# A change to a kernel

A Trainium2 kernel in Tile. Each change is traced through the code before it is run; then its result is given, and at the end why.

## The inputs

From the reference program:

~~~python
D_MODEL = 1024
BATCH = 1
SEQ = 512
DEPTH = 2
WINDOWS = (128, 512, 2048)
DILATIONS = (1, 4, 16)
N_GROUPS = 3
HEADS_PER_GROUP = 8
HEAD_DIM = 128
N_ATTN_HEADS = N_GROUPS * HEADS_PER_GROUP
ATTN_OUT_WIDTH = HEADS_PER_GROUP * HEAD_DIM
QKV_WIDTH = N_GROUPS * 3 * HEADS_PER_GROUP * HEAD_DIM
NUM_BUCKETS = 32
MAX_DISTANCE = 2048
LRU_WIDTH = D_MODEL
LRU_BLOCKS = 4
LRU_BLOCK_WIDTH = LRU_WIDTH // LRU_BLOCKS
LRU_CONV_WIDTH = 4
LRU_C = 8.0
D_FF = 3 * D_MODEL
FFN_CONV_WIDTH = 3
RMS_EPS = 1e-6
NEG_INF = -1e30
N_ATTN_LAYERS = (DEPTH + 1) // 2
N_LRU_LAYERS = DEPTH // 2
CHUNK = 64
Q_BLOCK = 128
N_MEM = 256
EPS = 1e-6
DA_HEADS = 4
DA_DIM = 64
DA_VDIM = 2 * DA_DIM
SB_HEADS = 4
SB_DIM = 64
MLA_HEADS = 4
MLA_NOPE = 64
MLA_ROPE = 32
MLA_V = 64
MLA_Q_RANK = 256
MLA_KV_RANK = 128
ROPE_THETA = 10000.0
MAX_DISTANCE_2 = 128
MEM_HEADS = 4
MEM_DIM = 64
D_FF_2 = 4 * D_MODEL
MIX_WIDTH = DA_HEADS * DA_VDIM + SB_HEADS * SB_DIM + MLA_HEADS * MLA_V
def setup_inputs(seed=0):
    out = dict(first_inputs(seed))
    for name, value in second_inputs(seed + 1).items():
        if name != "x":
            out[name + "_2"] = value
    return out
def setup_inputs(seed=0):
    import zlib
    import numpy as np
    out = dict(_drawn_inputs(seed))
    spreads = {}
    factors = {'lru_ga_b': 8.0,
     'lru_gx_b': 8.0,
     'rel_bias_2': 4.768,
     'mix_norm_g_2': 8.0,
     'da_q_norm_g_2': 8.0,
     'da_k_norm_g_2': 8.0,
     'da_lambda_2': 5.4,
     'da_subln_g_2': 8.0,
     'sb_out_g_2': 8.0,
     'mla_cq_norm_g_2': 8.0,
     'mla_ckv_norm_g_2': 8.0,
     'mla_q_norm_g_2': 8.0,
     'mla_k_norm_g_2': 8.0,
     'mla_out_g_2': 8.0,
     'memx_norm_g_2': 8.0,
     'mem_norm_g_2': 8.0,
     'mem_q_norm_g_2': 8.0,
     'mem_k_norm_g_2': 8.0,
     'ffn_norm_g_2': 6.582}
    for name, (base, spread) in spreads.items():
        noise = np.random.default_rng([zlib.crc32(name.encode()), seed]).standard_normal(out[name].shape)
        drawn = base * np.exp(spread * noise) if base else spread * noise
        out[name] = __import__('jax').numpy.asarray(drawn.astype(out[name].dtype))
    for name, factor in factors.items():
        out[name] = (out[name] * factor).astype(out[name].dtype)
    return out
~~~

## The kernel

This version passes the check below. Parts that the changes do not touch are left out, as marked.

~~~python
import math
from contextlib import ExitStack
import numpy as np
import concourse.bass as bass
import concourse.tile as tile
from concourse import mybir
from concourse.masks import make_identity
F32 = mybir.dt.float32
F32R = mybir.dt.float32r
I32 = mybir.dt.int32
AF = mybir.ActivationFunctionType
ALU = mybir.AluOpType
# ... lines 13 to 15 left out
S = 512
D = 1024
P = 128
NT = S // P
KD = D // P
NEG = -1e30
# ... lines 22 to 24 left out
def pipe(gens):
    live = []
    for g in gens:
        live.append(g)
        live = [x for x in live if next(x, 0) is None]
        yield
    while live:
        live = [x for x in live if next(x, 0) is None]
        yield
def chain(*gens):
    for g in gens:
        yield from g
def chain_list(*lists):
    return [g for l in lists for g in l]
def weave(*streams):
    live = list(streams)
    while live:
        live = [(g, n) for g, n in live if all([next(g, 0) is None for _ in range(n)])]
def halves(n, step):
    return [(i, min(n, i + step)) for i in range(0, n, step)]
class Net:
    def __init__(self, ctx, tc, a):
# ... lines 47 to 50 left out
        self.raws = pool("raws", 3)
        self.ws = pool("ws", 5)
        self.nrm = pool("nrm", 2)
# ... lines 54 to 56 left out
        self.ident = self.const.tile([P, P], F32, name="ident")
        make_identity(nc, self.ident)
        self.ones = self.const.tile([P, 1], F32, name="ones")
        nc.gpsimd.memset(self.ones, 1.0)
        self.x = self.const.tile([P, NT, D], F32, name="x")
        self.hT = self.const.tile([P, 2, KD, S], F32R, name="hT")
# ... lines 63 to 67 left out
        self.n = 0
        self.last_gelu = None
    def nm(self, s):
        self.n += 1
        return f"{s}_{self.n}"
    def bank(self):
# ... lines 74 to 92 stand in the diff
        mm(out, sh, ml, start=False, stop=False)
        mm(out, sl, mh, start=False, stop=last)
    def split_to(self, dst, src, hi=None):
        self.nc.scalar.copy(dst[:, 0], src)
        self.nc.vector.tensor_sub(dst[:, 1], src, dst[:, 0].bitcast(F32))
    def bcast_row(self, vec, n=D, tag="gb", pool=None):
        g = (pool or self.nrm).tile([P, n], F32, tag=tag, name=self.nm("gb"))
        self.nc.sync.dma_start(g, hbm(vec, 0, [[0, P], [1, n]]))
        return g
    def rsqrt(self, ss, scale, shape, tag):
        nc = self.nc
        t = self.tiny.tile([P, 4] + shape, F32, tag=tag, name=self.nm("rs"))
        v, y, nm, b = (t[:, i] for i in range(4))
        if shape[0] <= 1:
            nc.vector.tensor_scalar(v, ss, scale, EPS, op0=ALU.mult, op1=ALU.add)
            nc.gpsimd.tensor_tensor(y, v, self.mhalf[:, :shape[0]], op=ALU.pow)
        else:
            nc.scalar.activation(v, ss, AF.Ln, bias=self.eps, scale=scale)
            nc.vector.tensor_scalar(nm, ss, -0.5 * scale, -0.5 * EPS, op0=ALU.mult, op1=ALU.add)
# ... lines 112 to 114 left out
            nc.vector.scalar_tensor_tensor(y, b, 1.5, y, op0=ALU.add, op1=ALU.mult)
        return y
    def rms(self, src, n=D):
        nc = self.nc
        scr = self.nrm.tile([P, n], F32, tag="scr", name=self.nm("sq"), bufs=1)
        ss = self.tiny.tile([P, 1], F32, tag="ss", name=self.nm("ss"))
        nc.scalar.activation(scr, src, AF.Square, accum_out=ss)
        return self.rsqrt(ss, 1.0 / n, [1], "rs1")
    def to_T(self, src, dst, t):
        nc = self.nc
        for h in range(2):
            b = self.tbank()
            for j in range(4):
                k = 4 * h + j
                nc.tensor.transpose(b[:, j * P:(j + 1) * P], src[:, k * P:(k + 1) * P], self.ident)
            bv = b.rearrange("p (k c) -> p k c", k=4)
            self.split_to(dst[:, :, 4 * h:4 * h + 4, t * P:(t + 1) * P], bv)
    def prenorm(self, t, gb, dst=None, src=None):
        src = self.x[:, t] if src is None else src
        rstd = self.rms(src)
        xn = self.nrm.tile([P, D], F32, tag="xn", name=self.nm("xn"))
        self.nc.vector.scalar_tensor_tensor(xn, src, rstd, gb, op0=ALU.mult, op1=ALU.mult)
        yield
        yield
        self.to_T(xn, self.hT if dst is None else dst, t)
    def postnorm(self, y, t, gb):
        rstd = self.rms(y)
        self.nc.vector.scalar_tensor_tensor(y, y, rstd, gb, op0=ALU.mult, op1=ALU.mult)
        eng = self.nc.gpsimd if t < NT - 1 else self.nc.vector
        eng.tensor_add(self.x[:, t], self.x[:, t], y)
    def after(self, t):
        if self.next_g is None:
            self.nc.sync.dma_start(self.out[t * P:(t + 1) * P], self.x[:, t])
            return
        if self.next_gb is None:
            self.next_gb = self.bcast_row(self.next_g)
        yield from self.prenorm(t, self.next_gb)
    def up(self, out, w, cols=(0, S)):
        c0, c1 = cols
# ... lines 154 to 181 left out
    def toeplitz_view(self, scratch, L, h0, nh, c0, n):
        H = scratch.shape[1]
        return hbm(scratch, h0 * L + c0, [[H * L - 1, P], [L, nh], [1, n]])
    def attn(self, l):
        a, nc = self.a, self.nc
        Wq, Wo = a["attn_w_qkv"][0], a["attn_w_o"][0]
        SC = 128 ** -0.5
        hT = self.hT
        with ExitStack() as cx:
# ... lines 191 to 194 left out
            one = cx.enter_context(self.tc.tile_pool(name="at_c", bufs=1))
            sm = cx.enter_context(self.tc.tile_pool(name="at_s", bufs=2))
            scr = []
            LS = (383, 255, 255)
            def setup():
# ... lines 200 to 202 left out
                for g in range(3):
                    oh = self.nrm.tile([P, D], F32, tag="xn", name=self.nm("oh"))[:33, :LS[g]]
                    nc.sync.dma_start(oh, a[f"c_oh{g}"])
                    scr.append(self.dram.tile([P, 8, LS[g]], F32, name=f"tz{g}"))
                    self.toeplitz(lambda h, g=g: tb[:, g * 8 + h:g * 8 + h + 1], oh, LS[g], 8, scr[g],
                                  lambda: self.nrm.tile([P, D], F32, tag="scr", name=self.nm("fz"), bufs=1))
# ... lines 209 to 211 left out
            def qk_evac(dst, b, g, scale):
                src = b if g == 0 else b.rearrange("p (u r) -> p r u", r=4)
# ... lines 214 to 218 left out
            def proj(hp, g):
                base = g * 3072 + hp * 256
# ... lines 221 to 224 left out
                if hp == 0 and g == 0:
                    ws = [self.w_in(Wq, c) for _, c, _ in jobs]
                    bs = [self.bank() for _ in jobs]
# ... lines 228 to 258 left out
            def bias(hp):
# ... lines 260 to 262 left out
            def scores(hp, g):
# ... lines 264 to 266 left out
                for i in range(2):
                    h = 2 * hp + i
                    if g == 0:
                        p = self.nrm.tile([P, D], F32, tag=("xn", "gb")[i], name=self.nm("p0"))
                        bs = [self.bank(), self.bank()]
                        spans = [(0, 0, 1, 0, P), (1, 0, 2, P, 256), (2, 1, 2, 384, 256), (3, 1, 2, 640, 256)]
                        stat = ST[hp][0][:, i]
                    else:
                        p = p12.tile([P, S], F32, tag="p12", name=self.nm("p"))
                        bs = [self.bank()]
# ... lines 277 to 279 left out
                    nm = sm.tile([P, 4], F32, tag="nm", name=self.nm("nm"), bufs=4)
                    for t, bi, nk, o, n in spans:
                        bo = o - 384 * bi
                        k0 = (t + 1 - nk) * P
# ... lines 284 to 385 left out
    def ffn1(self, l, fill=None):
        a, nc = self.a, self.nc
        W1, W2 = a["ffn_w_up"][l], a["ffn_w_down"][l]
        NF, CH = 24, 4
        with ExitStack() as cx:
            acts = cx.enter_context(self.tc.tile_pool(name=f"ff1_{l}", bufs=8))
            tmp = cx.enter_context(self.tc.tile_pool(name=f"ff1t_{l}", bufs=3))
            one = cx.enter_context(self.tc.tile_pool(name=f"ff1c_{l}", bufs=1))
# ... lines 394 to 397 left out
            A = {}
# ... lines 399 to 405 left out
            def up_evac(f, bg, bv):
# ... lines 407 to 410 left out
                A[f] = acts.tile([P, 2, S], F32R, tag="act", name=self.nm("act"))
                self.split_to(A[f], g)
            def ups(fs, split=False):
                if split:
                    ws = [(self.w_in(W1, f * P), self.w_in(W1, (NF + f) * P)) for f in fs]
                    bs = [(self.bank(), self.bank()) for f in fs]
# ... lines 417 to 429 left out
            def down(c, first, last):
                def tail(t, h, b):
                    ys = yacc[:, t, h * 512:(h + 1) * 512]
                    if first:
                        nc.scalar.copy(ys, b)
                    else:
                        nc.vector.tensor_add(ys, ys, b)
                ks = list(range(c * CH, c * CH + CH))
# ... lines 438 to 489 left out
    def lru(self, l):
        a, nc = self.a, self.nc
        Win, Wo = a["lru_w_in"][0], a["lru_w_out"][0]
        with ExitStack() as cx:
            acts = cx.enter_context(self.tc.tile_pool(name="lru_a", bufs=8))
            xcs = cx.enter_context(self.tc.tile_pool(name="lru_x", bufs=4))
            tmp = cx.enter_context(self.tc.tile_pool(name="lru_t", bufs=2))
            one = cx.enter_context(self.tc.tile_pool(name="lru_c", bufs=1))
# ... lines 498 to 516 left out
            def xb(js, split=False):
                if split:
                    ws = [self.w_in(Win, j * P) for j in js]
                    bs = [self.bank() for j in js]
# ... lines 521 to 530 left out
            def gates(n):
# ... lines 532 to 534 left out
                for d in range(2):
                    j = 2 * n + d
                    th = []
                    for i in range(2):
# ... lines 539 to 543 left out
                        nc.scalar.activation(th[i], b, AF.Tanh, bias=hb[:, i, j:j + 1], scale=0.5)
# ... lines 545 to 547 left out
                    nc.scalar.activation(t, th[0], AF.Tanh, bias=c2, scale=c2)
                    nc.scalar.activation(y, th[0], AF.Exp, bias=c4, scale=c4)
                    nc.vector.tensor_scalar(t, t, -1.0, 0.0, op0=ALU.mult, op1=ALU.max)
                    nc.scalar.activation(y, y, AF.Copy, bias=0.5, scale=0.5)
                    nc.scalar.activation(dd, t, AF.Copy, bias=1.0)
                    nc.vector.tensor_mul(e, dd, y)
                    nc.vector.scalar_tensor_tensor(y, e, -2.0, y, op0=ALU.add, op1=ALU.mult)
                    nc.vector.tensor_mul(e, t, y)
                    nc.scalar.activation(e, e, AF.Copy, bias=1.0, scale=2.0)
                    nc.scalar.activation(t, t, AF.Sqrt)
                    bb = th[1]
                    nc.vector.scalar_tensor_tensor(bb, bb, 1.0, XC[j], op0=ALU.add, op1=ALU.mult)
                    nc.vector.tensor_mul(t, t, y)
                    nc.vector.tensor_mul(bb, bb, t)
                    nc.vector.tensor_tensor_scan(HS[:, j], e, bb, 0.0, op0=ALU.mult, op1=ALU.add)
            A = {}
            def gb(j):
                b = self.bank()
                self.up(b, self.w_in(Win, D + j * P))
                g = tmp.tile([P, S], F32, tag="g", name=self.nm("g"), bufs=2)
                nc.scalar.activation(g, b, AF.Gelu_apprx_tanh)
                nc.vector.scalar_tensor_tensor(g, HS[:, j], -1.0, g, op0=ALU.mult, op1=ALU.mult)
                A[j] = acts.tile([P, 2, S], F32R, tag="act", name=self.nm("gh"))
                self.split_to(A[j], g)
# ... lines 572 to 578 left out
            gb(0)
            gates(3)
            for j in range(1, 8):
                gb(j)
            yt = one.tile([P, NT, D], F32, name="lru_y", tag="hsy")
            self.out_proj(Wo, A, lambda t: yt[:, t], gpost)
    def out_proj(self, W, A, yt, gpost, mid=None):
        nc = self.nc
        def tail(t, h, b, last):
            ys = yt(t)[:, h * 512:(h + 1) * 512]
            if not last:
                nc.scalar.copy(ys, b)
            else:
                nc.vector.tensor_add(ys, ys, b)
        self.down(W, range(4), A, lambda *k: tail(*k, False))
        if mid is not None:
            mid()
        self.down_last(W, range(4, 8), A, lambda *k: tail(*k, True), lambda t: self.postnorm(yt(t), t, gpost))
    def setup2(self, pool):
        a, nc = self.a, self.nc
        L = 639
        self.da_scr = self.dram.tile([P, 8, L], F32, name="da_scr")
        tb = pool.tile([32, 8], F32, name="tb2")
        nc.sync.dma_start(tb, a["rel_bias_2"])
        oh = self.nrm.tile([P, D], F32, tag="xn", name=self.nm("oh"))[:32, :L]
# ... lines 604 to 614 stand in the diff
        nc.sync.dma_start(self.rope, a["c_rope"].rearrange("(t p) c f -> p t c f", p=P))
    def lnexp_tables(self):
        with ExitStack() as cx:
            if self.last_gelu is not None:
                cx.enter_context(self.tc.issue_after(self.last_gelu.ins))
            self.nc.scalar.preload_act_table_set("natural_log_exp_and_others")
        self.lnexp = True
    def small_cols(self, l):
        a, nc = self.a, self.nc
        rows = self.nrm.tile([P, D], F32, tag="xn", name=self.nm("rows"))[:10, :P]
# ... lines 625 to 628 left out
        for r, (v, m) in enumerate(vec):
            nc.sync.dma_start(rows[r:r + 1].rearrange("o (m c) -> o m c", m=m), hbm(v, 0, [[1, 1], [0, m], [1, P // m]]))
        b = self.tbank()
        nc.tensor.transpose(b[:, :10], rows, self.ident[:10, :10])
# ... lines 633 to 639 left out
        self.gc, self.g2 = c, g
        lp = self.nrm.tile([P, D], F32, tag="xn", name=self.nm("lp"))
# ... lines 642 to 649 left out
        nc.vector.tensor_scalar(sm[:, 5:6], sm[:, 4:5], -self.lam_init, None, op0=ALU.add)
        self.neglam = sm[:, 5:6]
    def head_rstd(self, src, nh, dh, tag):
        nc = self.nc
        sq = self.nrm.tile([P, D], F32, tag="scr", name=self.nm("hsq"), bufs=1)[:, :nh * dh].rearrange("p (h d) -> p h d", h=nh)
        ss = self.tiny.tile([P, nh], F32, tag=f"hss{nh}", name=self.nm("hss"))
        nc.scalar.activation(sq, src, AF.Square)
        nc.vector.reduce_sum(ss, sq, axis=AX.X)
        return self.rsqrt(ss, 1.0 / dh, [nh], f"hrs{nh}")
    def proj_tok(self, W, c0, width, consume):
        nk = 2 if width > 256 else 4
        ws = []
        def tok(t):
            if not ws:
                ws.extend(self.w_rows(W, k, nk, c0, width) for k in range(0, KD, nk))
            b = self.bank()
            for k in range(KD):
                w = ws[k // nk]
                self.mm3(b[:, :width], self.hT[:, 0, k, t * P:(t + 1) * P], self.hT[:, 1, k, t * P:(t + 1) * P],
                         w[:, 0, k % nk], w[:, 1, k % nk], k == 0, k == KD - 1)
            yield
            yield from consume(t, b)
        return [tok(t) for t in range(NT)]
    def exp_rows(self, p, stat, w):
        nm = self.tiny.tile([P, 1], F32, tag="nmax", name=self.nm("nmax"), bufs=8)
        self.nc.vector.tensor_scalar(nm, stat[:, 0:1], -1.0, None, op0=ALU.mult)
        self.nc.scalar.activation(p, p, AF.Exp, bias=nm, accum_out=stat[:, 1:2])
# ... lines 677 to 684 left out
    def o_scaled(self, b, nh, dh, c, pool, tag, bufs):
        nc = self.nc
        sq = self.nrm.tile([P, D], F32, tag="scr", name=self.nm("osq"), bufs=1)[:, :nh * dh].rearrange("p (h d) -> p h d", h=nh)
        ss = self.tiny.tile([P, 4], F32, tag="oss", name=self.nm("oss"))
        bv = b[:, :nh * dh].rearrange("p (h d) -> p h d", h=nh)
        nc.scalar.activation(sq, bv, AF.Square)
        nc.vector.reduce_sum(ss, sq, axis=AX.X)
        if c is not None:
            nc.vector.tensor_mul(ss, ss, c)
            nc.vector.tensor_mul(ss, ss, c)
        f = self.rsqrt(ss, 1.0 / dh, [4], "ors")
        if c is not None:
            nc.vector.tensor_mul(f, f, c)
        on = pool.tile([P, nh * dh], F32, tag=tag, name=self.nm("on"), bufs=bufs)
        nc.vector.tensor_mul(on.rearrange("p (h d) -> p h d", h=nh), bv, f[:, :, None].to_broadcast([P, nh, dh]))
        return on
    def y_write(self, on, nb, gcol, kb, i):
        nc = self.nc
        b = self.tbank()
        for j in range(nb):
            nc.tensor.transpose(b[:, j * P:(j + 1) * P], on[:, j * P:(j + 1) * P], self.ident)
        bv = b[:, :nb * P].rearrange("p (k c) -> p k c", k=nb)
        hi = self.hT[:, 0, kb:kb + nb, i * P:(i + 1) * P]
        nc.scalar.activation(hi, bv, AF.Copy, scale=gcol)
        nc.vector.scalar_tensor_tensor(self.hT[:, 1, kb:kb + nb, i * P:(i + 1) * P], bv, gcol, hi.bitcast(F32),
                                       op0=ALU.mult, op1=ALU.subtract)
    def mem_kv(self, l):
        a, nc = self.a, self.nc
        W = a["w_mem_kv_2"][l]
        gb = self.bcast_row(a["mem_norm_g_2"][l])
        mT = []
        def norm(t):
            m = self.raws.tile([P, D], F32, tag="raw", name=self.nm("mem"))
            nc.sync.dma_start(m, a["mem_2"][0, t * P:(t + 1) * P])
            mt = self.ws.tile([P, 2, KD, P], F32R, tag="w", name=self.nm("mT"))
            mT.append(mt)
            yield from self.prenorm(0, gb, dst=mt, src=m)
        yield from pipe(norm(t) for t in range(2))
        bs = [self.bank(), self.bank()]
        for k in range(0, KD, 2):
            w = self.w_rows(W, k, 2, 0)
            for t in range(2):
                for kk in range(2):
                    self.mm3(bs[t], mT[t][:, 0, k + kk], mT[t][:, 1, k + kk], w[:, 0, kk], w[:, 1, kk],
                             k + kk == 0, k + kk == KD - 1)
            yield
        for t in range(2):
            b = bs[t]
            kv = b[:, :256].rearrange("p (h d) -> p h d", h=4)
            r = self.head_rstd(kv, 4, 64, "m")
            kn = self.nrm.tile([P, D], F32, tag="xn", name=self.nm("kn"))[:, :256]
# ... lines 736 to 739 left out
            for j in range(2):
                nc.tensor.transpose(b2[:, j * P:(j + 1) * P], kn[:, j * P:(j + 1) * P], self.ident)
            nc.vector.tensor_copy(self.kTm[:, :, t * P:(t + 1) * P], b2[:, :256].rearrange("p (j c) -> p j c", j=2))
    def mix(self, l):
        a, nc = self.a, self.nc
        W, Wo = a["w_in_2"][l], a["w_out_2"][l]
        with ExitStack() as cx:
            one = cx.enter_context(self.tc.tile_pool(name=f"mx_c_{l}", bufs=1))
            b8 = cx.enter_context(self.tc.tile_pool(name=f"mx_b8_{l}", bufs=2))
            pTs = cx.enter_context(self.tc.tile_pool(name=f"mx_pt_{l}", bufs=3))
            ons = cx.enter_context(self.tc.tile_pool(name=f"mx_on_{l}", bufs=2))
            QS = one.tile([P, 2, 2, S], F32, name=self.nm("QS"), tag="QS")
            QZ = one.tile([P, 4, 2, S], F32, name=self.nm("QZ"), tag="b16")
            for q in (QZ, QS):
                nc.gpsimd.memset(q[64:128, :, 0], 0.0)
                nc.gpsimd.memset(q[0:64, :, 1], 0.0)
            gqk = one.tile([P, 2, 96], F32, name=self.nm("gqk"))
            weave((self.mem_kv(l), 1))
            self.small_cols(l)
            xd = self.dram.tile([S, D], F32, name=self.nm("xd"))
            for t in range(NT):
                nc.sync.dma_start(xd[t * P:(t + 1) * P], self.x[:, t])
            nc.sync.dma_start(gqk[:, 0], hbm(a["mla_q_norm_g_2"][l], 0, [[0, P], [1, 96]]))
            nc.sync.dma_start(gqk[:, 1], hbm(a["mla_k_norm_g_2"][l], 0, [[0, P], [1, 96]]))
# ... lines 764 to 773 stand in the diff
                qn = self.nrm.tile([P, D], F32, tag="xn", name=self.nm("qn"))[:, :512]
                nc.vector.tensor_mul(qn.rearrange("p (h d) -> p h d", d=64), bv, r[:, :, None].to_broadcast([P, 8, 64]))
                yield
                b2 = self.tbank()
                for h in range(4):
                    nc.tensor.transpose(b2[:, h * P:(h + 1) * P], qn[:, h * P:(h + 1) * P], self.ident)
                bt = b2.rearrange("p (h c) -> p h c", h=4)
                c = slice(t * P, (t + 1) * P)
                if q:
                    nc.scalar.activation(QZ[0:64, :, 0, c], bt[0:64], AF.Copy, scale=g2[0:64, 0:1])
                    nc.vector.tensor_scalar(QZ[64:128, :, 1, c], bt[64:128], g2[64:128, 0:1], None, op0=ALU.mult)
                else:
                    nc.scalar.copy(kT[:, :, c], bt)
            def v_evac(t, b):
                nc.scalar.copy(V[:, t], b)
                yield
            def sv_evac(t, b):
                nc.scalar.copy(VS[:, t], b[:, :256])
                nc.vector.tensor_copy(CQ[:, t], b[:, 256:])
                yield
            def ck_evac(t, b):
                nc.scalar.copy(CK[:, t], b[:, 32:192])
                yield
            def sb_proj(j):
                b = self.bank()
                self.up(b, self.w_in(W, 1536 + j * P))
                yield
                if j < 2:
                    nc.scalar.activation(QS[0:64, j, 0], b[0:64], AF.Copy, scale=0.125)
                    nc.vector.tensor_scalar(QS[64:128, j, 1], b[64:128], 0.125, None, op0=ALU.mult)
                else:
                    nc.scalar.copy(KS[:, j - 2], b)
# ... lines 806 to 809 left out
                for k in range(i + 1):
                    nc.tensor.matmul(o[:, oc:oc + dv], pT[:, k * P:(k + 1) * P], v(k), start=(k == 0), stop=(k == i))
            def da(i, h):
                w = (i + 1) * P
                if h == 0:
# ... lines 815 to 828 stand in the diff
                yield
                r = self.tiny.tile([P, 1], F32, tag="dar", name=self.nm("dar"))
                nc.vector.reciprocal(r, sc[:, h, 1, 1:2])
                nc.vector.scalar_tensor_tensor(r, r, sc[:, h, 0, 1:2], self.neglam, op0=ALU.mult, op1=ALU.mult)
                nc.vector.scalar_tensor_tensor(p[:, 0, :w], p[:, 1, :w], r, p[:, 0, :w], op0=ALU.mult, op1=ALU.add)
                yield from pv(o, h * P, p[:, 0], i, lambda k: V[:, k, h * P:(h + 1) * P], P)
                if h == 3:
                    yield
# ... lines 837 to 846 stand in the diff
                    O["s", i] = self.bank()
# ... lines 848 to 873 stand in the diff
                sq = self.nrm.tile([P, D], F32, tag="scr", name=self.nm("csq"), bufs=1)
                nc.scalar.activation(sq[:, :256], CQ[:, t], AF.Square, accum_out=ss[:, 0:1])
                nc.scalar.activation(sq[:, :128], CK[:, t, :128], AF.Square, accum_out=ss[:, 1:2])
                nc.scalar.activation(sq[:, :32], CK[:, t, 128:], AF.Square, accum_out=ss[:, 2:3])
                nc.vector.tensor_scalar(ss[:, 0:1], ss[:, 0:1], 0.5, None, op0=ALU.mult)
                r = self.rsqrt(ss[:, 0:2], 1.0 / 128, [2], "crs")
                nc.vector.tensor_scalar(xn[:, :256], CQ[:, t], r[:, 0:1], None, op0=ALU.mult)
                nc.vector.tensor_scalar(xn[:, 256:384], CK[:, t, :128], r[:, 1:2], None, op0=ALU.mult)
                yield
                b2 = self.tbank()
                cT = self.nrm.tile([P, 2, 4, P], F32R, tag="gb", name=self.nm("cT"))
                for j in range(3):
                    nc.tensor.transpose(b2[:, j * P:(j + 1) * P], xn[:, j * P:(j + 1) * P], self.ident)
                for j in range(3):
                    bj = b2[:, j * P:(j + 1) * P]
                    nc.scalar.activation(cT[:, 0, j], bj, AF.Copy, scale=gc[:, 5 + j:6 + j])
                    nc.vector.scalar_tensor_tensor(cT[:, 1, j], bj, gc[:, 5 + j:6 + j], cT[:, 0, j].bitcast(F32),
                                                   op0=ALU.mult, op1=ALU.subtract)
                yield
                bq, bk = self.bank(), self.bank()
                for k in range(2):
                    self.mm3(bq[:, :384], cT[:, 0, k], cT[:, 1, k], wq[:, 0, k], wq[:, 1, k], k == 0, k == 1)
                self.mm3(bk, cT[:, 0, 2], cT[:, 1, 2], wk[:, 0, 0], wk[:, 1, 0], True, True)
# ... lines 897 to 900 left out
                sq = self.nrm.tile([P, D], F32, tag="scr", name=self.nm("msq"), bufs=1)
# ... lines 902 to 907 left out
                nc.vector.tensor_scalar(s2[:, 4:8], s2[:, 4:8], ss[:, 2:3], None, op0=ALU.add)
                r2 = self.rsqrt(s2, 1.0 / 96, [8], "mrs")
                nc.vector.tensor_mul(MQ[:, t], bqv, r2[:, 0:4, None].to_broadcast([P, 4, 96]))
                nc.vector.tensor_mul(MK[:, t, :, :64], bkv[:, :, :64], r2[:, 4:8, None].to_broadcast([P, 4, 64]))
                nc.vector.tensor_mul(MK[:, t, :, 64:], CK[:, t, None, 128:].to_broadcast([P, 4, 32]),
                                     r2[:, 4:8, None].to_broadcast([P, 4, 32]))
                nc.scalar.copy(MV[:, t], bkv[:, :, 64:])
            MT = {}
            def mla_rope(i):
                x = (MQ, MK)[i]
                for t in range(NT):
                    nc.vector.tensor_mul(x[:, t], x[:, t], gqk[:, i, None].to_broadcast([P, 4, 96]))
                cs = [self.rope[:, :, None, j].to_broadcast([P, NT, 4, 16]) for j in range(2)]
                T = self.nrm.tile([P, D], F32, tag="xn", name=self.nm("rp")).rearrange(
                    "p (n t h f) -> p n t h f", n=4, t=NT, h=4)
                x1, x2 = x[:, :, :, 64:80], x[:, :, :, 80:96]
                v = nc.vector
                v.tensor_mul(T[:, 0], x1, cs[0])
                v.tensor_mul(T[:, 1], x2, cs[1])
                v.tensor_mul(T[:, 2], x2, cs[0])
# ... lines 928 to 934 stand in the diff
                    for t in range(NT):
                        nc.tensor.transpose(b[:96, t * P:(t + 1) * P], x[:, t, h], self.ident)
                    if i == 0:
                        nc.scalar.activation(MT[i][:96, h], b[:96], AF.Copy, scale=96 ** -0.5)
                    else:
                        nc.vector.tensor_copy(MT[i][:96, h], b[:96])
                    yield
            def mla(i, h):
                w = (i + 1) * P
                if h == 0:
                    O["m", i] = self.bank()
                    SC["m", i] = self.tiny.tile([P, 4, 2], F32, tag="mst", name=self.nm("mst"))
                o, sc = O["m", i], SC["m", i]
                b = self.bank()
                nc.tensor.matmul(b[:, :w], MT[0][:96, h, i * P:(i + 1) * P], MT[1][:96, h, :w], start=True, stop=True)
                p = self.nrm.tile([P, D], F32, tag=("gb", "xn")[h % 2], name=self.nm("mp"))
                nc.vector.tensor_tensor_reduce(out=p[:, :w], in0=b[:, :w], in1=self.cmask[:, 512 - w:],
                                               op0=ALU.add, op1=ALU.max, scale=1.0, scalar=-3e38,
                                               accum_out=sc[:, h, 0:1])
                self.exp_rows(p[:, :w], sc[:, h], w)
                yield
                yield from pv(o, h * 64, p, i, lambda k: MV[:, k, h], 64)
                if h == 3:
                    yield
                    c = self.tiny.tile([P, 4], F32, tag="mc", name=self.nm("mc"))
                    nc.vector.reciprocal(c, sc[:, :, 1])
# ... lines 961 to 1024 stand in the diff
        self.next_g, self.next_gb = self.gains[1], None
        QZ = [b_qz[:, i * 512:(i + 1) * 512].rearrange("p (j m c) -> p j m c", j=2, m=2) for i in range(2)]
        for q in QZ:
            nc.gpsimd.memset(q[64:128, :, 0], 0.0)
            nc.gpsimd.memset(q[0:64, :, 1], 0.0)
        oTs = [b_o[:, i * 512:(i + 1) * 512].rearrange("p (w j c) -> p w j c", w=2, j=2) for i in range(2)]
        wo = []
        def consume(t, b):
            if not wo:
                wo.extend(self.w_rows(Wo, 0, 2, h * 512) for h in range(2))
# ... lines 1035 to 1040 left out
            for j in range(2):
                nc.tensor.transpose(b2[:, j * P:(j + 1) * P], qn[:, j * P:(j + 1) * P], self.ident)
            bt = b2[:, :256].rearrange("p (j c) -> p j c", j=2)
            qz = QZ[t % 2]
            nc.scalar.activation(qz[0:64, :, 0], bt[0:64], AF.Copy, scale=self.g2[0:64, 1:2])
            nc.vector.tensor_scalar(qz[64:128, :, 1], bt[64:128], self.g2[64:128, 1:2], None, op0=ALU.mult)
# ... lines 1047 to 1049 left out
            bs = [self.bank(), self.bank()]
            for h in range(4):
                nc.tensor.matmul(bs[h // 2][:, (h % 2) * 256:(h % 2) * 256 + 256], qz[:, h // 2, h % 2],
                                 self.kTm[:, h // 2], start=True, stop=True)
            for j in range(2):
                nc.vector.reduce_max(sc[:, 0, 2 * j:2 * j + 2], bs[j].rearrange("p (h k) -> p h k", h=2), axis=AX.X)
            nc.vector.tensor_scalar(sc[:, 0], sc[:, 0], -1.0, None, op0=ALU.mult)
            for h in range(4):
                nc.scalar.activation(p[:, h], bs[h // 2][:, (h % 2) * 256:(h % 2) * 256 + 256], AF.Exp,
                                     bias=sc[:, 0, h:h + 1], accum_out=sc[:, 1, h:h + 1])
            yield
            o = self.bank()
            for j in range(2):
                b3 = self.tbank()
                for i in range(4):
                    nc.tensor.transpose(b3[:, i * P:(i + 1) * P],
                                        p[:, 2 * j + i // 2, (i % 2) * P:(i % 2 + 1) * P], self.ident)
# ... lines 1067 to 1076 left out
            on = b_n[:, 256:512]
            nc.vector.tensor_mul(on.rearrange("p (h d) -> p h d", h=4), o[:, :256].rearrange("p (h d) -> p h d", h=4),
# ... lines 1079 to 1081 left out
            for j in range(2):
                nc.tensor.transpose(b4[:, j * P:(j + 1) * P], on[:, j * P:(j + 1) * P], self.ident)
# ... lines 1084 to 1094 left out
    def ffn2(self, l):
        a, nc = self.a, self.nc
        W1, W2 = a["w_ff1_2"][l], a["w_ff2_2"][l]
        NF, CH = 32, 4
        with self.tc.tile_pool(name=f"ff2_{l}", bufs=8) as acts, \
                self.tc.tile_pool(name=f"ff2t_{l}", bufs=3) as tmp, self.tc.tile_pool(name=f"ff2w_{l}", bufs=2) as ws2:
            A = {}
            def up_evac(f, b):
# ... lines 1103 to 1105 left out
                A[f] = acts.tile([P, 2, S], F32R, tag="act", name=self.nm("act"))
                self.split_to(A[f], r)
            def ups(fs, split=False):
                if split:
                    ws = [self.w_in(W1, f * P) for f in fs]
                    bs = [self.bank() for f in fs]
# ... lines 1112 to 1122 left out
            def down(c, first, last):
                def tail(t, h, b):
                    xs = self.x[:, t, h * 512:(h + 1) * 512]
                    nc.vector.tensor_add(xs, xs, b)
                ks = list(range(c * CH, c * CH + CH))
# ... lines 1128 to 1139 left out
    def down_gen(self, W, ks, A, tail):
        for h in range(2):
            bs = [self.bank() for t in range(NT)]
            for i, k in enumerate(ks):
                if i % 2 == 0:
                    w = self.w_rows(W, k, 2, h * 512)
                for t in range(NT):
                    self.mm3(bs[t], A[k][:, 0, t * P:(t + 1) * P], A[k][:, 1, t * P:(t + 1) * P],
                             w[:, 0, i % 2], w[:, 1, i % 2], i == 0, i == len(ks) - 1)
                yield
            for t in range(NT):
                tail(t, h, bs[t])
    def down(self, W, ks, A, tail):
        weave((self.down_gen(W, ks, A, tail), 1))
    def down_last(self, W, ks, A, tail, post=None, pool=None):
        ws = [[self.w_rows(W, k, 2, h * 512, pool=pool if h else None) for k in ks[::2]] for h in range(2)]
        def tok(t):
            bs = []
# ... lines 1158 to 1170 left out
        weave((pipe(tok(t) for t in range(NT)), 1))
# ... lines 1172 to 1177 left out
        net.next_g, net.next_gb = a[gains[stages[0]]][layer[stages[0]]], None
        for t in range(NT):
            tc.nc.sync.dma_start(net.x[:, t], a["x"][0, t * P:(t + 1) * P])
        weave((pipe(net.after(t) for t in range(NT)), 1))
# ... lines 1182 to 1244 left out
_OUTS = [((1, S, D), 'float32')]
def kernel(**inputs):
# ... lines 1247 to 1255 left out
    shape, dtype = _OUTS[0]
# ... lines 1257 to 1261 left out
~~~

## The check

Each version is built for the chip and then run in the instruction-level simulator with its race detector on. The run must end, and the outputs must be finite and agree with the reference within bounds. A version can fail by a data race, a semaphore race, a deadlock, NaN or inf, wrong values, a read of memory that it has not written, or a refusal by the build. The simulator fills memory that was never written with NaN and refuses most reads of bytes that still belong to an earlier tile. Tile gives a tile its slot at its first write; tiles of one tag take their slots in the order in which the code first writes them, while other ready work may be reordered; a deadlock over slots is found when the kernel is built.

## Change 1, to the kernel above

~~~diff
--- before.py
+++ after.py
@@ -74,19 +74,19 @@
         return self.ps.tile([P, 512], F32, tag="acc", name=self.nm("acc"), bufs=6)
     def tbank(self):
         return self.ps.tile([P, 512], F32, tag="tr", name=self.nm("tr"), bufs=2)
-    def weight(self, src, shape, pool=None):
+    def weight(self, src, shape, pool=None, tag="w"):
         nc = self.nc
         a, b = shape
         raw = self.raws.tile([P, a, b], F32, tag="raw", name=self.nm("raw"), padded_shape=[P, 1024 // b, b])
         nc.sync.dma_start(raw, src)
-        w = (pool or self.ws).tile([P, 2, a, b], F32R, tag="w", name=self.nm("w"), padded_shape=[P, 2, 1024 // b, b])
+        w = (pool or self.ws).tile([P, 2, a, b], F32R, tag=tag, name=self.nm("w"), padded_shape=[P, 2, 1024 // b, b])
         nc.scalar.copy(w[:, 0], raw)
         nc.vector.tensor_sub(w[:, 1], raw, w[:, 0].bitcast(F32))
         return w
     def w_in(self, W, c0, width=P):
         return self.weight(W[:, c0:c0 + width].rearrange("(k p) c -> p k c", p=P), (W.shape[0] // P, width))
-    def w_rows(self, W, k0, nk, c0, width=512, pool=None):
-        return self.weight(W[k0 * P:(k0 + nk) * P, c0:c0 + width].rearrange("(k p) c -> p k c", p=P), (nk, width), pool)
+    def w_rows(self, W, k0, nk, c0, width=512, **k):
+        return self.weight(W[k0 * P:(k0 + nk) * P, c0:c0 + width].rearrange("(k p) c -> p k c", p=P), (nk, width), **k)
     def mm3(self, out, sh, sl, mh, ml, first, last):
         mm = self.nc.tensor.matmul
         mm(out, sh, mh, start=first, stop=False)
@@ -604,11 +604,11 @@
         nc.sync.dma_start(oh, a["c_ohda"])
         self.toeplitz(lambda h: tb[:, h:h + 1], oh, L, 8, self.da_scr,
                       lambda: self.nrm.tile([P, D], F32, tag="scr", name=self.nm("fz"), bufs=1))
-        self.smask = pool.tile([P, 512], F32, name="smask")
+        self.smask = pool.tile([P, P], F32, name="smask")
         self.cmask = pool.tile([P, 512], F32, name="cmask")
         nc.gpsimd.memset(self.smask, 0.0)
         nc.gpsimd.memset(self.cmask, 0.0)
-        nc.gpsimd.affine_select(out=self.smask[:, 384:], in_=self.smask[:, 384:], pattern=[[-1, P]], base=-1,
+        nc.gpsimd.affine_select(out=self.smask, in_=self.smask, pattern=[[-1, P]], base=-1,
                                 channel_multiplier=1, compare_op=ALU.is_ge, fill=NEG)
         nc.gpsimd.memset(self.cmask[0:64, 448:], NEG)
         self.rope = pool.tile([P, NT, 2, 16], F32, name="rope")
@@ -764,10 +764,15 @@
             gc, g2 = self.gc, self.g2
             kT = b8.tile([P, 4, S], F32, tag="b8", name=self.nm("kT"))
             V = b8.tile([P, NT, 512], F32, tag="b8", name=self.nm("V"))
-            KS = one.tile([P, 2, S], F32, name=self.nm("KS"), tag="KS")
-            VS = one.tile([P, NT, 256], F32, name=self.nm("VS"), tag="VS")
+            KV = one.tile([P, 2048], F32, name=self.nm("KV"), tag="KV")
+            KS = KV[:, :1024].rearrange("p (j c) -> p j c", j=2)
+            VS = KV[:, 1024:].rearrange("p (t c) -> p t c", t=NT)
             CQ = one.tile([P, NT, 256], F32, name=self.nm("CQ"), tag="CQ")
             CK = one.tile([P, NT, 160], F32, name=self.nm("CK"), tag="CK")
+            MV = CQ.rearrange("p t (h d) -> p t h d", h=4)
+            xf = self.x.rearrange("p t d -> p (t d)")
+            MQ = xf[:, :1536].rearrange("p (t h d) -> p t h d", t=NT, h=4)
+            MK = xf[:, 1536:3072].rearrange("p (t h d) -> p t h d", t=NT, h=4)
             def da_norm(t, b, q):
                 bv = b.rearrange("p (h d) -> p h d", d=64)
                 r = self.head_rstd(bv, 8, 64, "d")
@@ -815,14 +820,13 @@
                     O["d", i] = self.bank()
                     SC["d", i] = self.tiny.tile([P, 4, 2, 2], F32, tag="dast", name=self.nm("dast"))
                 o, sc = O["d", i], SC["d", i]
-                bias = self.nrm.tile([P, D], F32, tag="gb", name=self.nm("bd")).rearrange("p (m k) -> p m k", m=2)
-                nc.sync.dma_start(bias[:, :, 512 - w:], self.toeplitz_view(self.da_scr, 639, 2 * h, 2, 127 + 512 - w, w))
-                nc.gpsimd.memset(bias[0:64, :, 448:], NEG)
-                p = self.x[:, (4 * i + h) % NT].rearrange("p (m k) -> p m k", m=2)
+                p = self.nrm.tile([P, D], F32, tag=("xn", "gb")[h % 2], name=self.nm("bd")).rearrange("p (m k) -> p m k", m=2)
+                nc.sync.dma_start(p[:, :, :w], self.toeplitz_view(self.da_scr, 639, 2 * h, 2, 127 + 512 - w, w))
+                nc.gpsimd.memset(p[0:64, :, w - 64:w], NEG)
                 for m in range(2):
                     b = self.bank()
                     nc.tensor.matmul(b[:, :w], QZ[:, h, m, i * P:(i + 1) * P], kT[:, h, :w], start=True, stop=True)
-                    nc.vector.tensor_tensor_reduce(out=p[:, m, :w], in0=b[:, :w], in1=bias[:, m, 512 - w:],
+                    nc.vector.tensor_tensor_reduce(out=p[:, m, :w], in0=b[:, :w], in1=p[:, m, :w],
                                                    op0=ALU.add, op1=ALU.max, scale=1.0, scalar=-3e38,
                                                    accum_out=sc[:, h, m, 0:1])
                     self.exp_rows(p[:, m, :w], sc[:, h, m], w)
@@ -837,10 +841,10 @@
                     c = self.tiny.tile([P, 4], F32, tag="dac", name=self.nm("dac"))
                     nc.vector.reciprocal(c, sc[:, :, 0, 1])
                     on = self.o_scaled(o, 4, P, c, ons, "onda", 3)
-                    writes.append(lambda: self.y_write(on, 4, g2[:, 2:3], 0, i))
-                    if done:
-                        yield
-                        flush()
+                    yield
+                    self.y_write(on, 4, g2[:, 2:3], 0, i)
+                    yield
+                    yield from out_last(i)
             def sb(i, h):
                 w = (i + 1) * P
                 if h == 0:
@@ -848,26 +852,26 @@
                 o = O["s", i]
                 j, m = divmod(h, 2)
                 b = self.bank()
-                nc.tensor.matmul(b[:, :w], QS[:, j, m, i * P:(i + 1) * P], KS[:, j, :w], start=True, stop=True)
+                nc.tensor.matmul(b[:, :w], QS[:, j, m, i * P:(i + 1) * P], KS[:, j, :w], start=True, stop=False,
+                                 skip_group_check=True)
                 z = self.nrm.tile([P, D], F32, tag=("xn", "gb")[h % 2], name=self.nm("z")).rearrange("p (m k) -> p m k", m=2)
                 zm, e = z[:, 0, :w], z[:, 1, :w]
-                nc.vector.tensor_add(zm, b[:, :w], self.smask[:, 512 - w:])
-                nc.scalar.activation(e, zm, AF.Abs)
+                nc.tensor.matmul(b[:, w - P:w], self.ident, self.smask, start=False, stop=True, skip_group_check=True)
+                nc.scalar.activation(e, b[:, :w], AF.Abs)
                 nc.scalar.activation(e, e, AF.Exp, scale=-1.0)
                 nc.scalar.activation(e, e, AF.Ln, bias=1.0)
                 yield
-                nc.vector.scalar_tensor_tensor(e, zm, 0.0, e, op0=ALU.max, op1=ALU.add)
+                nc.vector.scalar_tensor_tensor(e, b[:, :w], 0.0, e, op0=ALU.max, op1=ALU.add)
                 rev = e[:, ::-1]
                 nc.vector.tensor_tensor_scan(rev, self.ones.to_broadcast([P, w]), rev, 0.0, op0=ALU.mult, op1=ALU.add)
-                nc.vector.tensor_sub(zm, zm, e)
+                nc.vector.tensor_sub(zm, b[:, :w], e)
                 nc.scalar.activation(zm, zm, AF.Exp)
                 yield
                 yield from pv(o, h * 64, zm, i, lambda k: VS[:, k, h * 64:(h + 1) * 64], 64)
                 if h == 3:
                     yield
-                    on = self.o_scaled(o, 4, 64, None, ons, "onsb", 2)
-                    yield
-                    self.y_write(on, 2, gc[:, 3:4], 4, i)
+                    on = self.o_scaled(o, 4, 64, None, ons, "onsb", 4)
+                    writes.append(lambda: self.y_write(on, 2, gc[:, 3:4], 4, i))
             def mla_up(t):
                 xn = self.nrm.tile([P, D], F32, tag="xn", name=self.nm("cn"))
                 ss = self.tiny.tile([P, 3], F32, tag="css", name=self.nm("css"))
@@ -928,7 +932,7 @@
                 v.tensor_mul(T[:, 3], x1, cs[1])
                 v.tensor_sub(x1, T[:, 0], T[:, 1])
                 v.tensor_add(x2, T[:, 2], T[:, 3])
-                MT[i] = b8.tile([P, 4, S], F32, tag="b8", name=self.nm("mT"))
+                MT[i] = one.tile([P, 4, S], F32, tag=("QS", "KV")[i], name=self.nm("mT"))
                 yield
                 for h in range(4):
                     b = self.tbank()
@@ -961,64 +965,64 @@
                     on = self.o_scaled(o, 4, 64, c, ons, "onml", 2)
                     yield
                     self.y_write(on, 2, gc[:, 4:5], 6, i)
-                    yield
-                    yield from out_last(i)
+                    done.append(i)
             done, writes = [], []
             def flush():
-                while writes:
-                    writes.pop(0)()
-            def finish():
-                done.append(1)
-                flush()
-                yield
+                for f in writes:
+                    f()
+                    yield
             units = [(i, h) for i in range(NT) for h in range(4)]
+            back = [(i, h) for i in (3, 2, 1, 0) for h in range(4)]
+            self.tc.print_pool_usage_by_space('SB') if False else None
+            weave((pipe(chain_list(self.proj_tok(W, 2048, 512, sv_evac), self.proj_tok(W, 2528, 192, ck_evac),
+                                   [sb_proj(j) for j in range(4)])), 1))
+            wq = self.weight(a["w_mla_uq_2"][l].rearrange("(k p) c -> p k c", p=P), (2, 384))
+            wk = self.weight(a["w_mla_ukv_2"][l].rearrange("(k p) c -> p k c", p=P), (1, 512))
             weave((pipe(chain_list(self.proj_tok(W, 0, 512, lambda t, b: da_norm(t, b, True)),
-                                   self.proj_tok(W, 512, 512, lambda t, b: da_norm(t, b, False)))), 1))
-            weave((pipe(da(i, h) for i, h in units), 1),
-                  (chain(pipe(chain_list(self.proj_tok(W, 1024, 512, v_evac), [sb_proj(j) for j in range(4)],
-                                         self.proj_tok(W, 2048, 512, sv_evac),
-                                         self.proj_tok(W, 2528, 192, ck_evac))), finish()), 2))
+                                   self.proj_tok(W, 512, 512, lambda t, b: da_norm(t, b, False)),
+                                   self.proj_tok(W, 1024, 512, v_evac))), 1),
+                  (chain(pipe(sb(i, h) for i, h in units), pipe(mla_up(t) for t in range(NT)),
+                         mla_rope(0), mla_rope(1)), 3))
             for t in range(NT):
                 nc.sync.dma_start(self.x[:, t], xd[t * P:(t + 1) * P])
-            M3 = one.tile([P, 4 * S * 2], F32, name=self.nm("M3"), tag="b16")
-            MQ = M3[:, :1536].rearrange("p (t h d) -> p t h d", t=NT, h=4)
-            MK = M3[:, 1536:3072].rearrange("p (t h d) -> p t h d", t=NT, h=4)
-            MV = M3[:, 3072:].rearrange("p (t h d) -> p t h d", t=NT, h=4)
-            wq = self.weight(a["w_mla_uq_2"][l].rearrange("(k p) c -> p k c", p=P), (2, 384))
-            wk = self.weight(a["w_mla_ukv_2"][l].rearrange("(k p) c -> p k c", p=P), (1, 512))
             A = {k: self.hT[:, :, k] for k in range(KD)}
             def tail(t, h, b):
                 xs = self.x[:, t, h * 512:(h + 1) * 512]
                 nc.vector.tensor_add(xs, xs, b)
-            weave((pipe(sb(i, h) for i, h in units), 1),
-                  (chain(pipe(mla_up(t) for t in range(NT)), mla_rope(0), mla_rope(1),
-                         self.down_gen(Wo, range(0, 4), A, tail)), 1))
-            wl, part = [], []
+            def part(ks, t, h, ws):
+                b = self.bank()
+                for i, k in enumerate(ks):
+                    w = ws[i // 2]
+                    self.mm3(b, A[k][:, 0, t * P:(t + 1) * P], A[k][:, 1, t * P:(t + 1) * P],
+                             w[:, 0, i % 2], w[:, 1, i % 2], i == 0, i == len(ks) - 1)
+                return b
+            def out_mid():
+                for h in range(2):
+                    ws = [self.w_rows(Wo, k, 2, h * 512) for k in (4, 6)]
+                    while len(done) < NT:
+                        yield
+                    for t in (3, 2, 1, 0):
+                        b = part(range(4, 8), t, h, ws)
+                        yield
+                        tail(t, h, b)
+                wl.extend([self.w_rows(Wo, k, 2, 0) for k in (0, 2)])
+                for i, tag in enumerate(("QS", "KV")):
+                    wl.append(self.w_rows(Wo, 2 * i, 2, 512, pool=one, tag=tag))
+                self.next_gb = self.bcast_row(self.next_g, tag="CQ", pool=one)
+            wl = []
             def out_last(t):
-                assert part
-                if not wl:
-                    wl.extend(self.w_rows(Wo, 6, 2, h * 512) for h in range(2))
-                bs = []
-                for h in range(2):
-                    b = self.bank()
-                    bs.append(b)
-                    for i in range(2):
-                        k = 6 + i
-                        self.mm3(b, A[k][:, 0, t * P:(t + 1) * P], A[k][:, 1, t * P:(t + 1) * P],
-                                 wl[h][:, 0, i], wl[h][:, 1, i], i == 0, i == 1)
+                assert wl
+                bs = [part(range(4), t, h, wl[2 * h:2 * h + 2]) for h in range(2)]
                 yield
                 for h in range(2):
                     tail(t, h, bs[h])
                 yield from self.after(t)
-                ready.append(t)
-            def mark():
-                part.append(1)
-                yield
-            ready = []
+            weave((chain(flush(), pipe(chain_list([mla(i, h) for i, h in units], [da(i, h) for i, h in back]))), 1),
+                  (out_mid(), 2))
             al = lambda t, n, dt=F32: one.tile([P, n], dt, tag=t, name=self.nm("al"))
-            weave((pipe(mla(i, h) for i, h in units), 1),
-                  (chain(self.down_gen(Wo, range(4, 6), A, tail), mark()), 1))
-            self.memory(l, al("QS", 2048), al("KS", 1024), al("VS", 1024, F32R), al("CQ", 1024), al("CK", 640))
+            b16 = al("b16", 4096)
+            b8s = [b8.tile([P, 2048], d, tag="b8", name=self.nm("al")) for d in (F32, F32R)]
+            self.memory(l, b8s[0], b16[:, :1024], b8s[1], b16[:, 1024:2048], b16[:, 2048:3072])
     def memory(self, l, b_p, b_qz, b_o, b_t, b_n):
         a, nc = self.a, self.nc
         W, Wo = a["w_mem_q_2"][l], a["w_mem_o_2"][l]
~~~

### Trace

1. The diff in order.
 - `weight` and `w_rows` take `tag` and keywords.
 - `smask` shrinks to [P, P].
 - `KS` and `VS` become views of `KV`. `MV` aliases `CQ`, and `MQ`/`MK` alias `self.x`.
 - `da` builds its scores in an `nrm` tile ("xn"/"gb") that first holds the bias. It then calls `y_write` and `out_last`.
 - `sb` adds its mask by a second matmul and holds its PSUM bank until `zm`. Its `y_write` is deferred, with "onsb" at 4 buffers.
 - `MT` goes to tags "QS" and "KV".
 - The weaves are reordered: `wq`/`wk` come early, the q/k/v projections run beside `sb`, `mla_up` and `mla_rope`, and `out_mid`/`out_last` are new. The aliases for `memory` come from "b16" and "b8".

2. `weight`/`w_rows`: `down_last` passes `pool=` by keyword, and `proj_tok` passes `width` as the fifth positional argument. Both still bind. The padded shape for "QS"/"KV" is 2*2*512 = 2048 floats, which equals the 2048 of `QS` and of `KV`. Closed.

3. Mask by matmul: `self.ident` as stationary operand gives ident.T @ smask = smask in columns w-P to w. The first matmul has `start=True` over :w, so the second adds. The keep condition is p - c - 1 >= 0, as before. A row of -1e30 gives Exp 0, Ln 0, e 0 and zm exp 0, all finite. VectorE takes one PSUM input per instruction, which the Trainium skill allows. Closed.

4. `da`: the DMA fills `p[:, :, :w]` from the same view as before. The memset covers w-64 to w, the former columns 448 to 512 once shifted by 512-w. `in1` and `out` are the same elements. Closed.

5. Aliases: `mla_up(t)` reads `CQ[:, t]` before `MV[:, t]` is written over the same 256 columns. x is stored in `xd` before `MQ`/`MK` are written, and reloaded after `mla_rope`. `MT` claims "QS"/"KV" after the chained `sb` pipe has been issued. Each order is a tracked dependency.

6. Is `assert wl` met? Let `mla(3,3)` start at step s and `pv` have n yields. `done.append` comes at step s+3+n, and `out_mid` then needs 9 calls at 2 a step, ending at s+7+n. `da(3,3)` enters `out_last` at s+8+n. The margin is one step. Closed, if `pv` yields equally for both; part of `pv` is left out.

7. Tag "w" in the second weave. `self.ws = pool("ws", 5)` gives five slots. `wq` and `wk` are allocated before the weave and are read only by `mla_up(0..3)`. `proj_tok(W, 0, 512, ...)` has width 512, so nk = 2 and it makes four tiles, w1 to w4. Live: 2 + 4 = 6 against 5. So `wq`, `wk`, w1, w2 and w3 take the slots, and w4 waits. The question is whether one of the five can be released without w4.

8. Releasing w1 needs the k = 0, 1 matmuls of tok(0) to tok(3), each into its own "acc" bank. Ready matmuls may move ahead, so tok(1..3) could use w1 first if tok(3) gets a bank. There are 6 "acc" banks, first written in code order. The weave runs one step of the projections, then three calls of the `sb` pipe.
 - Step 1: tok0's bank; `sb` units 0, 1, 2 (calls 1 to 3).
 - Step 2: tok0's `da_norm` (a "scr" tile, then `qn` in "xn"); tok1's bank; units 3, 4, 5 (calls 4 to 6).
 - Step 3: tok0's `tbank`; tok1's `da_norm`; tok2's bank; units 6, 7, 8 (calls 7 to 9).
 - Step 4: tok3's bank.

9. tok0's bank is complete only after k = 6, 7, which need w4. Therefore tok0's "scr" tile, its `qn` and its "tr" tile are not written while w4 waits. Tiles of a tag are first written in code order, so later "xn", "scr" and "tr" tiles wait behind them.
 - Unit 4 (h = 0) and unit 6 (h = 2) use "xn" for `z`, after `qn` in code. `Abs` has to write `e` in `z`, so b4 and b6 get their matmuls but cannot be drained.
 - O["s",0] is read by `o_scaled` of unit 3. That call comes at call 8 or later even with one yield in `pv`, and its "scr" tile follows tok0's "scr" tile of step 2. It stays held.

10. Bank count before tok3: tok0, tok1 and tok2 (all unfinished without w4), O["s",0], b4, b6. That is 6 of 6. The banks of units 0 to 3 and 5 drain. tok3's bank comes later in code than b6, so it has none to take and w1 cannot be released. O["s",1] points the same way: its first write needs unit 4's transposes, whose "tr" tile stands behind tok0's.

11. The other exit is releasing `wq`/`wk`. `mla_up` starts with `xn` in tag "xn" and follows all sixteen `sb` units in the chain. Its "xn" tile stands behind `qn`, which needs w4. The cycle is w4 → slot → `mla_up(3)` or tok3's matmul → tiles behind tok0's → tok0 → w4.

12. Could weights of the first weave alter the count? They are all read in that weave and can be released, as can the `mT` tiles of `mem_kv`. They free slots, but five remains the total. In the old order `wq`/`wk` came after the projections, and `down_gen` followed `mla_up`, so the six did not meet.

13. Remaining places: `out_mid` takes "QS", "KV" and "CQ" only after all `mla` blocks. `after` overwrites `hT` columns t after both reads of those columns. "onsb" adds 2048 bytes and `smask` saves 1536; the total cannot be formed.

14. Weighing: no fault was found in values or dependencies. The "w" tag needs six live tiles from five slots, and both ways to free one wait on the blocked tile. This follows from the ordering by tag, on every schedule. The forecast is that building the kernel finds a deadlock over slots.

Verdict before the run: it deadlocks (chance of passing: 5 in 100).

### Result

The version deadlocked.

~~~text
DeadlockException: Deadlock detected!
Tile al_2184_14807 (needed by I-14810, InstMemset from kernel.py::1032) is waiting for a slot of tag 'b16' of pool 'mx_c_0' (bufs=1); all of that tag's slots are held by QZ_1546_11769.
Tile gb_2062_14310 (needed by I-14311, InstDMACopy from kernel.py::100) is waiting for a slot of tag 'CQ' of pool 'mx_c_0' (bufs=1); all of that tag's slots are held by CQ_1597_11993.
Tile w_1642_12390 (needed by I-12391, InstTensorCopy from kernel.py::83) is waiting for a slot of tag 'w' of pool 'ws' (bufs=5); all of that tag's slots are held by w_1632_12365, w_1634_12370, w_1636_12375, w_1638_12380, w_1640_12385.
Tile raw_1725_12796 (needed by I-12797, InstDMACopy from kernel.py::81) is waiting for a slot of tag 'raw' of pool 'raws' (bufs=3); all of that tag's slots are held by raw_1641_12388, raw_1721_12786, raw_1723_12791.
If the tiles on a line above must be live at the same time, raise bufs= for their tag or give some of them another tag.
  line 1262, in kernel: with tile.TileContext(nc) as tc:
~~~

## Trying a fix

Step 7 found it. The "w" line names w_1642 (w4) waiting for `ws`'s five slots, held by w_1632 (`wq`), w_1634 (`wk`) and w_1636, w_1638, w_1640 (w1 to w3). The "raw", "CQ" and "b16" lines queue behind this. One of the six tiles needs another tag.

~~~diff
--- before.py
+++ after.py
@@ -978,10 +978,10 @@
                                    [sb_proj(j) for j in range(4)])), 1))
             wq = self.weight(a["w_mla_uq_2"][l].rearrange("(k p) c -> p k c", p=P), (2, 384))
-            wk = self.weight(a["w_mla_ukv_2"][l].rearrange("(k p) c -> p k c", p=P), (1, 512))
+            wk = self.weight(a["w_mla_ukv_2"][l].rearrange("(k p) c -> p k c", p=P), (1, 512), pool=b8, tag="b8")
             weave((pipe(chain_list(self.proj_tok(W, 0, 512, lambda t, b: da_norm(t, b, True)),
                                    self.proj_tok(W, 512, 512, lambda t, b: da_norm(t, b, False)),
                                    self.proj_tok(W, 1024, 512, v_evac))), 1),
                   (chain(pipe(sb(i, h) for i, h in units), pipe(mla_up(t) for t in range(NT)),
-                         mla_rope(0), mla_rope(1)), 3))
+                         mla_rope(0), mla_rope(1)), 4))
             for t in range(NT):
                 nc.sync.dma_start(self.x[:, t], xd[t * P:(t + 1) * P])
~~~

`wq` and four projection tiles fill five "w" slots. `wk`, padded to 2048 floats, fits a "b8" slot without new space; `kT` takes the other. `V` then needs `mla_up(3)` finished. `V` is first written in step 10, after 36 calls at rate 4; `mla_up(3)` ends near call 25 plus `pv`'s yields, against 27 calls at rate 3. The risks are left-out yields and a hidden fault in the last weave. Chance of passing: 72 in 100.

The patched version passed the check.

The run confirms that moving `wk` to "b8" and raising the rate to 4 ends the deadlock, and that the space and left-out yields sufficed in the check; it was not run on a chip. The patch cures the fault. It adds one wait: `V`'s first write now waits for `wk`'s last read, the matmuls into `bk` in `mla_up(3)`, and not for all of `mla_up(3)` as the try says. Rate 4 was not run apart from the move, so its need is unproven. The try's count rests partly on `pv`'s left-out yields, as it says.

## Why change 1 failed

The deciding rule is Tile's, as stated with the check: tiles of one tag are first written in code order, so a tile that cannot yet be written, for want of a slot or of its data, also holds back the later tiles of its tag, even those on which the release of the wanted slot depends. Here `w4` wants the slot, and `tok(0)`'s "scr", "xn" and "tr" tiles want the data that `w4` gives. Before change 1, `wq` and `wk` were created after the projections, and `mla_up` preceded `down_gen` in its chain.

On a chip. The build stops while the instructions are being ordered, so no program exists and nothing reaches a chip.

The trace in hindsight. The forecast was right. Steps 7 and 11 decided it, the first with the count of live tiles and the second by closing the exit through `mla_up`. One statement is false, without effect on the forecast: step 1 calls `out_last` new, but the old code had it, called from `mla`; the change gave it another body and another caller.

Step 10's "6 of 6" bank count rests on the partly left-out `pv`, and the message prints no "acc" line. It may be that `tok(3)` stood behind the unwritten `O["s",1]`, which the step also mentions, rather than behind full banks. Step 6's one-step margin assumes equal yields in `pv`; the patched version keeps those lines and passed. Steps 3 to 5 are likewise supported by that pass.

To carry over. When weights are created ahead of woven streams, add those still unread to the tiles one projection needs at once and compare with the tag's slots; then check whether their reader, or the read that would free one of the projection's own tiles, stands in code order of any shared tag behind a tile that cannot be written until the waiting one is.
